# A change to a kernel

A Trainium2 kernel in Tile for eight cores. Each change is traced through the code before it is run; then its result is given, and at the end why.

## The inputs

From the reference program:

~~~python
D_MODEL = 1024
BATCH = 1
SEQ = 2048
DEPTH = 1
CHUNK = 64
POOL_WIDTH = D_MODEL // 2
POOL_WINDOWS = (2, 4, 8, 16)
N_POOL_GROUPS = len(POOL_WINDOWS)
POOL_GROUP = POOL_WIDTH // N_POOL_GROUPS
SB_WIDTH = D_MODEL - POOL_WIDTH
SB_HEAD_DIM = 64
SB_HEADS = SB_WIDTH // SB_HEAD_DIM
Q_BLOCK = 128
D_FF = 4 * D_MODEL
PLE_DIM = 256
IN_WIDTH = POOL_WIDTH + 3 * SB_WIDTH
EPS = 1e-6
kernel_name = "hybrid_pool_stickbreaking_block"
_drawn_inputs = setup_float32
def setup_float32(seed: int = 0) -> dict:
    key = jax.random.key(0)
    ks = jax.random.split(key, 20)
    f32 = jnp.float32
    def nrm(k, shape, fan_in):
        return jax.random.normal(k, shape, f32) * (fan_in ** -0.5)
    def gain(k, shape):
        return 1.0 + 0.05 * jax.random.normal(k, shape, f32)
    return {
        "x": jax.random.normal(ks[0], (BATCH, SEQ, D_MODEL), f32),
        "p": jax.random.normal(ks[1], (DEPTH, BATCH, SEQ, PLE_DIM), f32),
        "g_mix_pre": gain(ks[2], (DEPTH, D_MODEL)),
        "w_in": nrm(ks[3], (DEPTH, D_MODEL, IN_WIDTH), D_MODEL),
        "w_pool": nrm(ks[4], (DEPTH, N_POOL_GROUPS, POOL_GROUP, POOL_GROUP), POOL_GROUP),
        "pool_scale": gain(ks[5], (DEPTH, POOL_WIDTH)),
        "g_sb": gain(ks[6], (DEPTH, SB_WIDTH)),
        "w_out": nrm(ks[7], (DEPTH, D_MODEL, D_MODEL), D_MODEL),
        "g_mix_post": gain(ks[8], (DEPTH, D_MODEL)),
        "g_mlp_pre": gain(ks[9], (DEPTH, D_MODEL)),
        "w_up": nrm(ks[10], (DEPTH, D_MODEL, D_FF), D_MODEL),
        "w_down": nrm(ks[11], (DEPTH, D_FF, D_MODEL), D_FF),
        "g_mlp_post": gain(ks[12], (DEPTH, D_MODEL)),
        "w_ple_gate": nrm(ks[13], (DEPTH, D_MODEL, D_MODEL), D_MODEL),
        "w_ple_proj": nrm(ks[14], (DEPTH, PLE_DIM, D_MODEL), PLE_DIM),
        "g_ple": gain(ks[15], (DEPTH, D_MODEL)),
    }
def setup_float32(seed=0):
    import zlib
    import numpy as np
    out = dict(_drawn_inputs(seed))
    spreads = {}
    factors = {}
    for name, (base, spread) in spreads.items():
        noise = np.random.default_rng([zlib.crc32(name.encode()), seed]).standard_normal(out[name].shape)
        drawn = base * np.exp(spread * noise) if base else spread * noise
        out[name] = __import__('jax').numpy.asarray(drawn.astype(out[name].dtype))
    for name, factor in factors.items():
        out[name] = (out[name] * factor).astype(out[name].dtype)
    return out
def setup_inputs():
    return {k: jnp.asarray(v).astype(jnp.bfloat16) for k, v in setup_float32(0).items()}
~~~

## The kernel

This version passes the check below.

~~~python
import numpy as np
import ml_dtypes
import concourse.bass as bass
from concourse import mybir
BF = mybir.dt.bfloat16
F32 = mybir.dt.float32
AF = mybir.ActivationFunctionType
ALU = mybir.AluOpType
GROUPS = [list(range(8))]
EPS = 1e-6
WINDOWS = (2, 4, 8, 16)
def input_shard_spec():
    return {}
def _tables():
    stat = np.zeros((128, 256), np.float32)
    stat[:, :128] = np.eye(128)
    t = np.arange(128)
    stat[:, 128:] = np.where(t[None, :] < t[:, None], 0.0, -30000.0)
    i = np.arange(128)
    own = np.zeros((8, 128, 4, 128), np.float32)
    halo = np.zeros((8, 32, 2, 4, 128), np.float32)
    d = i[None, :] - i[:, None]
    hd = i[None, :] - (np.arange(16)[:, None] - 16)
    for r in range(8):
        for g, w in enumerate(WINDOWS):
            cnt = np.minimum(128 * r + i + 1, w)[None, :]
            own[r, :, g] = np.where((d >= 0) & (d < w), 1.0 / cnt, 0.0) - (d == 0)
            if r > 0:
                halo[r, :16, 0, g] = np.where(hd < w, 1.0 / w, 0.0)
            halo[r, 16:, 1, g] = np.where(hd < w, 1.0 / w, 0.0)
    bf = ml_dtypes.bfloat16
    return stat.astype(bf), own.reshape(8, 128, 512).astype(bf), halo.reshape(8, 32, 1024).astype(bf)
def kernel(tc, ins, outs):
    nc = tc.nc
    x, p, out = ins["x"], ins["p"], outs[0]
    stat_np, own_np, halo_np = _tables()
    stat_d = nc.inline_tensor(stat_np, name="stat_tab")
    own_d = nc.inline_tensor(own_np, name="own_tab")
    halo_d = nc.inline_tensor(halo_np, name="halo_tab")
    pid = nc.sync.partition_id()
    from contextlib import ExitStack
    with ExitStack() as st:
        cst = st.enter_context(tc.sbuf_pool(name="cst", bufs=1))
        wk = st.enter_context(tc.sbuf_pool(name="wk", bufs=1))
        big = st.enter_context(tc.sbuf_pool(name="big", bufs=1))
        ps = st.enter_context(tc.psum_pool(name="ps", bufs=1))
        SLOT = 8192
        def place(slot, shape, dt, name, byte=0, bufs=1):
            return big.tile(shape, dt, name=name, tag=name, bufs=bufs, offset=slot * SLOT + byte)
        def psum(shape, dt, tag):
            bufs = {"z": 2, "tr": 1, "o": 1, "acc0": 1, "acc1": 1, "mm": 2}[tag]
            return ps.tile(shape, dt, name=tag, tag=tag, bufs=bufs)
        SY = mybir.DependencyInfo(mybir.DependencyClass.Sync, mybir.DependencyReason.DATA)
        def behind(load, inst):
            tc.add_manual_dep(load.ins, inst.ins.name, SY, reason="keeps the DMA queues short for an exchange")
        mh = cst.tile([128, 8], F32, name="mh")
        zero = cst.tile([128, 1], F32, name="zero")
        nc.gpsimd.memset(zero[:], 0.0)
        nc.gpsimd.memset(mh[:], -0.5)
        warm = cst.tile([128, 1], F32, name="warm")
        nc.scalar.activation(warm[:], zero[:], AF.Sigmoid)
        xt = [cst.tile([128, 1024], BF, name=f"x{T}") for T in range(2)]
        xh = place(4, [32, 1024], BF, "xh", 6144)
        for T in range(2):
            nc.sync.dma_start(out=xt[T][:], in_=x[0, bass.ds(pid * 128 + 1024 * T, 128), :])
        stat = cst.tile([128, 256], BF, name="stat")
        nc.scalar.dma_start(out=stat[:], in_=stat_d[:, :])
        ident = stat[:, 0:128]
        dmask = stat[:, 128:256]
        grow = cst.tile([24, 128], BF, name="grow")
        nc.scalar.dma_start(out=grow[0:8, :], in_=ins["g_mix_pre"][0].rearrange("(k p) -> k p", p=128))
        nc.scalar.dma_start(out=grow[8:16, :], in_=ins["g_mlp_pre"][0].rearrange("(k p) -> k p", p=128))
        nc.scalar.dma_start(out=grow[16:20, :], in_=ins["g_sb"][0].rearrange("(k p) -> k p", p=128))
        nc.scalar.dma_start(out=grow[20:24, :], in_=ins["pool_scale"][0].rearrange("(k p) -> k p", p=128))
        w_in = ins["w_in"][0].rearrange("(k p) n -> p k n", p=128)
        w_up = ins["w_up"][0].rearrange("(k p) n -> p k n", p=128)
        w_dn = ins["w_down"][0].rearrange("(f j p) n -> f p j n", p=128, j=4)
        w_gt = ins["w_ple_gate"][0].rearrange("(k p) n -> p k n", p=128)
        win = []
        def load_win(lo, slot):
            w = place(slot, [128, 8, 512], BF, f"win{slot}")
            nc.sync.dma_start(out=w[:], in_=w_in[:, :, lo:lo + 512])
            win.append(w)
        load_win(512, 0)
        load_win(1024, 1)
        nc.sync.dma_start(out=xh[0:16, :], in_=x[0, bass.ds((pid * 128 + 2032) % 2048, 16), :])
        nc.sync.dma_start(out=xh[16:32, :], in_=x[0, bass.ds(pid * 128 + 1008, 16), :])
        load_win(1536, 2)
        load_win(0, 3)
        Mo = [place(7, [128, 512], BF, f"Mo{T}", 3072 + 1024 * T) for T in range(2)]
        Mh = place(7, [32, 2, 512], BF, "Mh", 5120)
        wpool = cst.tile([128, 4, 128], BF, name="wpool")
        pt = [place(4, [128, 256], BF, f"pt{T}", 4608 + 512 * T) for T in range(2)]
        wple = place(6, [128, 2, 1024], BF, "wple")
        gbc = {}
        gbc["g_ple"] = place(6, [128, 1024], BF, "gple", 4096)
        for n in ("g_mix_post", "g_mlp_post"):
            gbc[n] = cst.tile([128, 1024], BF, name=n)
        wout = place(8, [128, 8, 1024], BF, "wout")
        w_ot = ins["w_out"][0].rearrange("(k p) n -> p k n", p=128)
        def load(trig, out_, in_):
            d = nc.sync.dma_start(out=out_, in_=in_)
            if trig is not None:
                behind(d, trig)
        def load_pool(trig):
            load(trig, Mo[0][:], own_d[bass.ds(pid, 1), :, :].rearrange("o p c -> (o p) c"))
            load(None, Mo[1][:], own_d[1, :, :])
            load(None, Mh[:].rearrange("p a b -> p (a b)"), halo_d[bass.ds(pid, 1), :, :].rearrange("o p c -> (o p) c"))
            load(None, wpool[:], ins["w_pool"][0].rearrange("g c d -> c g d"))
        def load_ple(trig):
            for T in range(2):
                load(trig, pt[T][:], p[0, 0, bass.ds(pid * 128 + 1024 * T, 128), :])
            load(trig, wple[:], ins["w_ple_proj"][0].rearrange("(k p) n -> p k n", p=128))
            load_g("g_ple", trig)
        def load_g(n, trig):
            load(trig, gbc[n][:], ins[n][0, :].partition_broadcast(128))
        def load_wout(h, trig):
            ks = slice(4 * h, 4 * h + 4)
            load(trig, wout[:, ks, :], w_ot[:, ks, :])
        def load_up(fc, slot, nm="u", trig=None):
            w = place(slot, [128, 8, 512], BF, f"{nm}{fc}")
            d = nc.sync.dma_start(out=w[:], in_=w_up[:, :, fc * 512:(fc + 1) * 512])
            if trig is not None:
                behind(d, trig)
            return w
        def load_dn(fc, slot, nm="d", trig=None):
            w = place(slot, [128, 4, 1024], BF, f"{nm}{fc}")
            d = nc.sync.dma_start(out=w[:], in_=w_dn[fc])
            if trig is not None:
                behind(d, trig)
            return w
        def load_gt(n, slot, trig=None):
            w = place(slot, [128, 8, 512], BF, f"gt{n}")
            d = nc.sync.dma_start(out=w[:], in_=w_gt[:, :, n * 512:(n + 1) * 512])
            if trig is not None:
                behind(d, trig)
            return w
        rqk = [cst.tile([128, 8, 2, 128], BF, name=f"rqk{T}") for T in range(2)]
        rv = [cst.tile([128, 8, 64], BF, name=f"rv{T}") for T in range(2)]
        ro = [cst.tile([128, 8, 64], BF, name=f"ro{T}") for T in range(2)]
        def rsq(ms, w=1, scale2=None):
            rs = wk.tile([128, 8], F32, name="rs", tag="rs", bufs=6)[0:ms.shape[0], 0:w]
            nc.gpsimd.tensor_scalar(out=rs, in0=ms, scalar1=EPS, scalar2=None, op0=ALU.add)
            nc.gpsimd.tensor_tensor(out=rs, in0=rs, in1=mh[0:ms.shape[0], 0:w], op=ALU.pow)
            return rs
        def square(src, n, scale, ms):
            junk = wk.tile([128, 1024], BF, name="junk", tag="junk", bufs=1)
            nc.scalar.activation(junk[0:src.shape[0], 0:n], src, AF.Square, scale=scale, accum_out=ms)
        def msq():
            return wk.tile([128, 2], F32, name="ms", tag="ms", bufs=6)
        hnT = place(4, [128, 8, 288], BF, "hnT")
        hh = place(7, [128, 8, 32], BF, "hh", 7168)
        mqk = [place(5, [64, 8, 2, 128], BF, f"mqk{T}", 4096 * T) for T in range(2)]
        mv = [place(6, [128, 8, 64], BF, f"mv{T}", 6144 + 1024 * T) for T in range(2)]
        gT = cst.tile([128, 24], F32, name="gT")
        def norm(src, P):
            ms = msq()
            square(src, 1024, 1.0 / 32, ms[0:P, 0:1])
            rs = rsq(ms[0:P, 0:1])
            hn = wk.tile([128, 1024], BF, name="hn", tag="hn", bufs=2)
            nc.vector.tensor_scalar(out=hn[0:P, :], in0=src, scalar1=rs, scalar2=None, op0=ALU.mult)
            return hn
        def halo_T():
            dd["h"] = norm_T(hnH, 32, [], "mm")
        def halo_evac():
            nc.vector.tensor_tensor(out=hh[:], in0=dd["h"][:, :, 0:32], in1=gT[:, 0:8].unsqueeze(2).to_broadcast([128, 8, 32]), op=ALU.mult)
        def norm_T(hn, P, dst, tag="tr"):
            tp = psum([128, 8, 128], BF, tag)
            for k in range(8):
                nc.tensor.transpose(tp[:, k, 0:P], hn[0:P, k * 128:(k + 1) * 128], ident[0:P, 0:P])
            for (lo, n, d) in dst:
                nc.vector.tensor_tensor(out=d, in0=tp[:, :, lo:lo + n], in1=gT[:, 0:8].unsqueeze(2).to_broadcast([128, 8, n]), op=ALU.mult)
            return tp
        colA = (16, 160)
        dd = {}
        def qk(T, c):
            c0 = colA[T]
            q4 = psum([128, 4, 128], F32, "mm")
            for h in range(4):
                for k in range(8):
                    nc.tensor.matmul(q4[:, h, :], lhsT=win[c][:, k, h * 128:(h + 1) * 128], rhs=hnT[:, k, c0:c0 + 128], start=(k == 0), stop=(k == 7))
            dd["qk", T, c] = q4
        def qk_evac(T, c):
            q4 = dd["qk", T, c]
            mv_ = mqk[T][:, :, c, :].rearrange("p (j g) t -> p g j t", g=2)
            nc.vector.tensor_copy(mv_[:, 0], q4[0:64])
            nc.scalar.copy(mv_[:, 1], q4[64:128])
        def vproj(T):
            c0 = colA[T]
            v = psum([128, 512], F32, "mm")
            for k in range(8):
                nc.tensor.matmul(v[:], lhsT=hnT[:, k, c0:c0 + 128], rhs=win[2][:, k, :], start=(k == 0), stop=(k == 7))
            dd["v", T] = v
        def v_evac(T):
            v = dd["v", T]
            nc.vector.tensor_copy(mv[T][:], v[:].rearrange("p (h c) -> p h c", h=8))
        om = [cst.tile([128, 8, 64], BF, name=f"om{T}") for T in range(2)]
        def send_qk(cc, T, sem):
            i1 = cc.remote_dma_broadcast_einops(rqk[T][0:64].rearrange("p s c t -> p s (c t)"), mqk[T][:].rearrange("p s c t -> p s (c t)"), remote_sem=sem, rearrange="R p S f -> S p R f")
            cc.wait_inc(sem, i1, acquire=[rqk[T][:]])
        def send_v(cc, T, sem):
            i2 = cc.remote_dma_broadcast_einops(rv[T][:], mv[T][:], remote_sem=sem, rearrange="R p S f -> S p R f")
            cc.wait_inc(sem, i2, acquire=[rv[T][:]])
        def send_o(cc, T, sem):
            i2 = cc.remote_dma_broadcast_einops(ro[T][:], om[T][:], remote_sem=sem, rearrange="R p S f -> S p R f")
            cc.wait_inc(sem, i2, acquire=[ro[T][:]])
        class Piece:
            pass
        def attention(after):
            pieces = []
            for T in range(2):
                for r in reversed(range(8)):
                    blk = Piece()
                    blk.R = blk.o = None
                    lst = [(T, r + 1)] + ([(0, 8)] if T else [])
                    for pi, (Tk, nb) in enumerate(lst):
                        q = Piece()
                        q.blk, q.T, q.r, q.Tk, q.nb = blk, T, r, Tk, nb
                        q.first, q.last = pi == 0, pi == len(lst) - 1
                        pieces.append(q)
            osm = [wk.tile([128, 8, 64], F32, name=f"os{T}", tag="os", bufs=1) for T in range(1)] * 2
            mso = [cst.tile([128, 8], F32, name=f"mso{T}") for T in range(2)]
            def Z(q):
                blk, n = q.blk, q.nb * 128
                R = q.R = wk.tile([128, 1025], F32, name="R", tag="R", bufs=4)
                if q.first:
                    nc.gpsimd.memset(R[:, n:n + 1], 1.0)
                for c0 in reversed(range(0, q.nb, 4)):
                    c1 = min(c0 + 4, q.nb)
                    z = psum([128, 512], F32, "z")
                    w = (c1 - c0) * 128
                    has = q.first and c1 == q.nb
                    nc.tensor.matmul(z[:, 0:w], lhsT=rqk[q.T][:, q.r, 0, :], rhs=rqk[q.Tk][:, c0:c1, 1, :], start=True, stop=not has)
                    if has:
                        nc.tensor.matmul(z[:, w - 128:w], lhsT=ident, rhs=dmask, start=False, stop=True)
                    nc.scalar.activation(R[:, c0 * 128:c0 * 128 + w], z[:, 0:w], AF.Sigmoid, scale=-0.125)
            def S(q):
                R, n = q.R, q.nb * 128
                if not q.first:
                    nc.vector.tensor_copy(R[:, n:n + 1], q.blk.R[:, 0:1])
                rv_ = R[:, 0:n][:, ::-1]
                nc.vector.tensor_tensor_scan(out=rv_, data0=rv_, data1=zero[:].to_broadcast([128, n]), initial=1.0 if q.first else R[:, n:n + 1], op0=ALU.mult, op1=ALU.add)
                q.blk.R = R
                q.a = wk.tile([128, 1024], BF, name="a", tag="a", bufs=4)
                nc.gpsimd.tensor_tensor(out=q.a[:, 0:n], in0=R[:, 1:n + 1], in1=R[:, 0:n], op=ALU.subtract)
            def TR(q):
                tp = psum([128, 8, 128], BF, "tr")
                for j in range(q.nb):
                    nc.tensor.transpose(tp[:, j, :], q.a[:, j * 128:(j + 1) * 128], ident)
                q.aT = wk.tile([128, 8, 128], BF, name="aT", tag="aT", bufs=2)
                nc.scalar.copy(q.aT[:, 0:q.nb, :], tp[:, 0:q.nb, :])
            ends = ({4: 8, 1: 4, 0: 1}, {4: 8, 1: 4, 0: 1})
            cur = {}
            def AV(q):
                T, r = q.T, q.r
                if q.first and (r == 7 or r + 1 in ends[T]):
                    cur["o"] = psum([128, 4, 64], F32, "o")
                    cur["lo"] = max(lo for lo in ends[T] if lo <= r)
                o, lo = cur["o"], cur["lo"]
                for j in range(q.nb):
                    nc.tensor.matmul(o[:, r - lo, :], lhsT=q.aT[:, j, :], rhs=rv[q.Tk][:, j, :], start=q.first and j == 0, stop=q.last and j == q.nb - 1)
                q.o = o
            def batch(q):
                return q.last and q.r in ends[q.T]
            def N1(q):
                lo, hi = q.r, ends[q.T][q.r]
                nc.vector.tensor_copy(osm[q.T][:, lo:hi, :], q.o[:, 0:hi - lo, :])
            def N2(q):
                for r in range(q.r, ends[q.T][q.r]):
                    square(osm[q.T][:, r, :], 64, 0.125, mso[q.T][:, r:r + 1])
            def N3(q):
                lo, hi = q.r, ends[q.T][q.r]
                q.rs = rsq(mso[q.T][:, lo:hi], hi - lo)
            def N4(q):
                lo, hi = q.r, ends[q.T][q.r]
                nc.vector.tensor_tensor(out=om[q.T][:, lo:hi, :], in0=osm[q.T][:, lo:hi, :], in1=q.rs.unsqueeze(2).to_broadcast([128, hi - lo, 64]), op=ALU.mult)
                if q.r == 0:
                    after(q.T)
            steps, nA = [], None
            N, LA = len(pieces), 3
            def add(cost, f, i):
                if 0 <= i < N:
                    steps.append((cost * pieces[i].nb, lambda: f(pieces[i])))
            def late(f, i):
                if 0 <= i < N and batch(pieces[i]):
                    steps.append((0, lambda: f(pieces[i])))
            for j in range(LA):
                add(128, Z, j)
                add(0, S, j)
            for i in range(N + 2):
                add(128, Z, i + LA)
                late(N2, i - 2)
                add(128, TR, i)
                late(N3, i - 2)
                add(0, S, i + LA)
                late(N4, i - 2)
                if 0 <= i - 2 and pieces[i - 2].T == 0 and pieces[i - 2].r == 0:
                    nA = len(steps)
                add(64, AV, i - 1)
                late(N1, i - 1)
            return steps, nA
        ypT = cst.tile([128, 4, 256], BF, name="ypT")
        us = [place(7, [128, 512], BF, f"us{T}", 1024 * T) for T in range(2)] + [place(7, [32, 512], BF, "ush", 2048)]
        def u_proj(b):
            lo, n = ((16, 128), (160, 128), None)[b] or (0, 32)
            u = psum([128, 512], F32, "mm")
            for k in range(8):
                l = hnT[:, k, lo:lo + n] if b < 2 else hh[:, k, :]
                nc.tensor.matmul(u[0:n, :], lhsT=l, rhs=win[3][:, k, :], start=(k == 0), stop=(k == 7))
            dd["u", b] = u[0:n, :]
        def u_evac(b):
            nc.scalar.copy(us[b][:], dd["u", b])
        def pool_win(T):
            d = psum([128, 4, 128], F32, "mm")
            for g in range(4):
                cs = slice(g * 128, (g + 1) * 128)
                nc.tensor.matmul(d[:, g, :], lhsT=us[T][:, cs], rhs=Mo[T][:, cs], start=True, stop=False)
                nc.tensor.matmul(d[:, g, :], lhsT=us[2][:, cs], rhs=Mh[:, T, cs], start=False, stop=True)
            dd["d", T] = d
        def pool_evac(T):
            d = dd["d", T]
            dd[T] = wk.tile([128, 4, 128], BF, name="dpool", tag="dpool", bufs=2)
            nc.vector.tensor_copy(dd[T][:], d[:])
        def pool_mm(T):
            y = psum([128, 4, 128], F32, "mm")
            for g in range(4):
                nc.tensor.matmul(y[:, g, :], lhsT=wpool[:, g, :], rhs=dd[T][:, g, :], start=True, stop=True)
            dd["y", T] = y
        def y_evac(T):
            y = dd["y", T]
            nc.vector.tensor_tensor(out=ypT[:, :, T * 128:(T + 1) * 128], in0=y[:], in1=gT[:, 20:24].unsqueeze(2).to_broadcast([128, 4, 128]), op=ALU.mult)
        H = (slice(0, 512), slice(512, 1024))
        e = [cst.tile([128, 1024], BF, name=f"e{T}") for T in range(2)]
        pTs = {}
        def ple_T(T):
            tp = psum([128, 2, 128], BF, "mm")
            for k in range(2):
                nc.tensor.transpose(tp[:, k, :], pt[T][:, k * 128:(k + 1) * 128], ident)
            dd["p", T] = tp
        def ple_T_evac(T):
            tp = dd["p", T]
            pT = place((4, 7)[T], [128, 2, 128], BF, f"pT{T}", (5632, 7680)[T])
            nc.vector.tensor_copy(pT[:], tp[:])
            pTs[T] = pT
        def ple_mm(T):
            pe = [psum([128, 512], F32, f"acc{n}") for n in range(2)]
            ms = msq()
            for n in range(2):
                for k in range(2):
                    nc.tensor.matmul(pe[n][:], lhsT=pTs[T][:, k, :], rhs=wple[:, k, H[n]], start=(k == 0), stop=(k == 1))
            dd["pe", T] = pe, ms
        def ple_sq(T):
            pe, ms = dd["pe", T]
            for n in range(2):
                square(pe[n][:], 512, 1.0 / 32, ms[:, n:n + 1])
        def ple_rs(T):
            pe, ms = dd["pe", T]
            nc.gpsimd.tensor_tensor(out=ms[:, 0:1], in0=ms[:, 0:1], in1=ms[:, 1:2], op=ALU.add)
            dd["prs", T] = rsq(ms[:, 0:1])
        def ple_e(T):
            pe, ms = dd["pe", T]
            rs = dd["prs", T]
            for n in range(2):
                nc.vector.scalar_tensor_tensor(out=e[T][:, H[n]], in0=pe[n][:], scalar=rs, in1=gbc["g_ple"][:, H[n]], op0=ALU.mult, op1=ALU.mult)
        ht = [cst.tile([128, 1024], F32, name=f"h{T}") for T in range(2)]
        srs = [cst.tile([128, 1], F32, name=f"srs{T}") for T in range(2)]
        state = [Piece(), Piece()]
        def resid(T, acc, ms, g, base, s=None):
            c = Piece()
            def r1():
                c.m1 = wk.tile([128, 1], F32, name="m1", tag="m1", bufs=4)
                nc.vector.tensor_scalar(out=c.m1[:], in0=ms[:, 1:2], scalar1=ms[:, 0:1], scalar2=1.0, op0=ALU.add, op1=ALU.mult)
                if s is not None:
                    nc.vector.tensor_scalar(out=c.m1[:], in0=c.m1[:], scalar1=s, scalar2=s, op0=ALU.mult, op1=ALU.mult)
                c.rs = rsq(c.m1[:])
            def r2():
                if s is not None:
                    rs2 = wk.tile([128, 1], F32, name="m1", tag="m1", bufs=4)
                    nc.vector.tensor_mul(rs2[:], c.rs, s)
                    c.rs = rs2[:]
                state[T].hb = wk.tile([128, 1024], BF, name="hn", tag="hn", bufs=2)
                for n in range(2):
                    tmp = wk.tile([128, 512], F32, name="tmp", tag="tmp", bufs=2)
                    nc.vector.scalar_tensor_tensor(out=tmp[:], in0=acc[n][:], scalar=c.rs, in1=gbc[g][:, H[n]], op0=ALU.mult, op1=ALU.mult)
                    nc.vector.tensor_add(ht[T][:, H[n]], tmp[:], base[:, H[n]])
            def r3():
                for n in range(2):
                    nc.scalar.copy(state[T].hb[:, H[n]], ht[T][:, H[n]])
            return r1, r2, r3
        def tpose(T, gcol=None):
            hb = state[T].hb
            hT = wk.tile([128, 8, 128], BF, name="h2T", tag="h2T", bufs=2)
            for n in range(2):
                tp = psum([128, 8, 128], BF, ("tr", "mm")[n])
                for k in range(4):
                    nc.tensor.transpose(tp[:, k, :], hb[:, (4 * n + k) * 128:(4 * n + k + 1) * 128], ident)
                ks = slice(4 * n, 4 * n + 4)
                if gcol is None:
                    if n == 0:
                        nc.scalar.copy(hT[:, ks, :], tp[:, 0:4, :])
                    else:
                        nc.vector.tensor_copy(hT[:, ks, :], tp[:, 0:4, :])
                else:
                    nc.vector.tensor_tensor(out=hT[:, ks, :], in0=tp[:, 0:4, :], in1=gT[:, gcol + 4 * n:gcol + 4 * n + 4].unsqueeze(2).to_broadcast([128, 4, 128]), op=ALU.mult)
            state[T].hT = hT
        def mix_steps(T):
            s = state[T]
            def ys():
                tp = s.tp = psum([128, 4, 128], BF, "mm")
                rof = ro[T][:].rearrange("p h c -> p (h c)")
                for k in range(4):
                    nc.tensor.transpose(tp[:, k, :], rof[:, k * 128:(k + 1) * 128], ident)
            def ys_evac():
                tp = s.tp
                s.ysT = wk.tile([128, 4, 128], BF, name="ysT", tag="ysT")
                nc.vector.tensor_tensor(out=s.ysT[:], in0=tp[:], in1=gT[:, 16:20].unsqueeze(2).to_broadcast([128, 4, 128]), op=ALU.mult)
            def half(n):
                if n == 0:
                    s.acc = [psum([128, 512], F32, (f"acc{n}", "z")[T]) for n in range(2)]
                    s.ms = msq()
                for k in range(8):
                    l = ypT[:, k, T * 128:(T + 1) * 128] if k < 4 else s.ysT[:, k - 4, :]
                    nc.tensor.matmul(s.acc[n][:], lhsT=l, rhs=wout[:, k, H[n]], start=(k == 0), stop=(k == 7))
                square(s.acc[n][:], 512, 1.0 / 32, s.ms[:, n:n + 1])
                if n == 1:
                    s.r = resid(T, s.acc, s.ms, "g_mix_post", xt[T])
            def scale():
                ms = msq()
                square(ht[T][:], 1024, 1.0 / 32, ms[:, 0:1])
                s.ms2 = ms
            def scale2():
                ms = s.ms2
                nc.gpsimd.tensor_scalar(out=srs[T][:], in0=ms[:, 0:1], scalar1=EPS, scalar2=None, op0=ALU.add)
                nc.gpsimd.tensor_tensor(out=srs[T][:], in0=srs[T][:], in1=mh[:, 1:2], op=ALU.pow)
            return [(512, ys), (800, None), (0, ys_evac), (4096, lambda: half(0)), (4096, lambda: half(1)), (1200, None), (0, lambda: s.r[0]()), (1200, None),
                    (0, lambda: s.r[1]()), (3500, None), (0, lambda: s.r[2]()), (2000, None), (0, scale), (3000, None), (0, scale2)]
        def mlp_steps(T, order, weights):
            s = state[T]
            steps = [(1024, lambda: tpose(T, 8))]
            ms_, ts_ = {}, {}
            def up(i, half):
                fc = order[i]
                wu = weights[fc][0]
                if half == 0:
                    ms_[i] = psum([128, 4, 128], F32, "mm")
                m = ms_[i]
                for j in (0, 1) if half == 0 else (2, 3):
                    for k in range(8):
                        nc.tensor.matmul(m[:, j, :], lhsT=wu[:, k, j * 128:(j + 1) * 128], rhs=s.hT[:, k, :], start=(k == 0), stop=(k == 7))
            def act(i):
                    m = ms_[i]
                    r_ = wk.tile([128, 4, 128], BF, name="relu", tag="relu", bufs=2)
                    nc.scalar.activation(r_[:], m[:], AF.Relu)
                    ts_[i] = wk.tile([128, 4, 128], BF, name="mT", tag="mT", bufs=3)
                    nc.vector.tensor_mul(ts_[i][:], r_[:], r_[:])
            def down(i, half):
                fc = order[i]
                wd = weights[fc][1]
                last = i == len(order) - 1
                if i == 0 and half == 0:
                    s.acc = [psum([128, 512], F32, f"acc{n}") for n in range(2)]
                    s.ms = msq()
                pairs = [(j, half) for j in range(4)] if last else [(j, n) for j in (2 * half, 2 * half + 1) for n in range(2)]
                for j, n in pairs:
                    nc.tensor.matmul(s.acc[n][:], lhsT=ts_[i][:, j, :], rhs=wd[:, j, H[n]], start=(i == 0 and j == 0), stop=(last and j == 3))
                if last:
                    square(s.acc[half][:], 512, 1.0 / 32, s.ms[:, half:half + 1])
                    if half == 1:
                        s.r = resid(T, s.acc, s.ms, "g_mlp_post", ht[T], s=srs[T][:])
            n = len(order)
            for i in range(n + 1):
                for half in range(2):
                    if i < n:
                        steps.append((2048, lambda i=i, half=half: up(i, half)))
                if i < n:
                    steps.append((0, lambda i=i: act(i)))
                for half in range(2):
                    if i >= 1:
                        steps.append((2048, lambda i=i, half=half: down(i - 1, half)))
            steps += [(1200, None), (0, lambda: s.r[0]()), (1200, None), (0, lambda: s.r[1]()), (3500, None), (0, lambda: s.r[2]())]
            return steps
        ob = [[cst.tile([128, 512], BF, name=f"ob0{n}") for n in range(2)], [place(12 + n, [128, 512], BF, f"ob1{n}") for n in range(2)]]
        def gate_steps(T, wg, after):
            s = state[T]
            def g_(n):
                g = psum([128, 512], F32, "mm")
                for k in range(8):
                    nc.tensor.matmul(g[:], lhsT=s.hT[:, k, :], rhs=wg[n][:, k, :], start=(k == 0), stop=(k == 7))
                gs = wk.tile([128, 512], BF, name="gs", tag="gs", bufs=2)
                nc.scalar.activation(gs[:], g[:], AF.Sigmoid)
                nc.vector.tensor_mul(gs[:], gs[:], e[T][:, H[n]])
                nc.vector.tensor_add(ob[T][n][:], gs[:], ht[T][:, H[n]])
                after(n)
            return [(1024, lambda: tpose(T)), (4096, lambda: g_(0)), (4096, lambda: g_(1))]
        def merge(*tracks):
            items = []
            for ti, (steps, lo, hi) in enumerate(tracks):
                tot = sum(c for c, _ in steps) or 1
                acc = 0
                for i, (c, f) in enumerate(steps):
                    items.append((lo + (hi - lo) * acc / tot, ti, i, f))
                    acc += c
            items.sort(key=lambda t: t[:3])
            for it in items:
                if it[3] is not None:
                    it[3]()
        E_ = mybir.EngineType
        st.enter_context(tc.manual_schedule(engines={E_.PE, E_.Activation, E_.DVE, E_.Pool, E_.SP}))
        hnA = norm(xt[0][:], 128)
        hnB = norm(xt[1][:], 128)
        for T in range(2):
            nc.gpsimd.memset(rqk[T][64:128, :, :, :], 0.0)
        gp = psum([128, 24], BF, "tr")
        nc.tensor.transpose(gp[:], grow[:], ident[0:24, 0:24])
        nc.vector.tensor_copy(gT[:], gp[:])
        norm_T(hnA, 128, [(0, 128, hnT[:, :, 16:144])])
        cm = tc.collective(replica_groups=GROUPS, sems=4, shared_outs=[rqk[0][:], rqk[1][:], rv[0][:], rv[1][:]])
        cc1 = cm.__enter__()
        qk(0, 0)
        qk_evac(0, 0)
        norm_T(hnB, 128, [(0, 128, hnT[:, :, 160:288])])
        qk(0, 1)
        qk_evac(0, 1)
        send_qk(cc1, 0, cc1.sems[0])
        hnH = norm(xh[:], 32)
        vproj(0)
        v_evac(0)
        send_v(cc1, 0, cc1.sems[1])
        load_pool(cc1.last_trigger)
        load_g("g_mix_post", None)
        load_g("g_mlp_post", None)
        load_wout(0, None)
        W = {}
        box = {}
        def e1b(which):
            if which == 0:
                send_qk(cc1, 1, cc1.sems[2])
            else:
                send_v(cc1, 1, cc1.sems[3])
                trig = cc1.last_trigger
                cm.__exit__(None, None, None)
                load_wout(1, trig)
                W[0] = (load_up(0, 10), None)
        def open_e2():
            box["cm"] = tc.collective(replica_groups=GROUPS, sems=2, shared_outs=[ro[0][:], ro[1][:]])
            box["cc"] = box["cm"].__enter__()
        def e2(T):
            cc = box["cc"]
            send_o(cc, T, cc.sems[T])
            trig = cc.last_trigger
            if T == 0:
                W[0] = (W[0][0], load_dn(0, 11, trig=trig))
                W[1] = (load_up(1, 12), load_dn(1, 13))
                load_ple(None)
                W[2] = (load_up(2, 0), load_dn(2, 1))
                W[3] = (load_up(3, 2), load_dn(3, 3))
            else:
                box["trig"] = trig
                box["cm"].__exit__(None, None, None)
        steps, nA = attention(e2)
        G = (400, None)
        L = lambda f, *a: (0, lambda: f(*a))
        P = lambda c, f, *a: (c, lambda: f(*a))
        fill = [P(4096, qk, 1, 0), L(qk_evac, 1, 0), P(4096, qk, 1, 1), L(qk_evac, 1, 1), G, L(e1b, 0), P(4096, vproj, 1), L(v_evac, 1), G, L(e1b, 1), P(512, halo_T), P(4096, u_proj, 0), L(halo_evac), P(4096, u_proj, 1), L(u_evac, 0), P(4096, u_proj, 2), L(u_evac, 1), G, L(u_evac, 2),
                P(1024, pool_win, 0), G, P(1024, pool_win, 1), L(pool_evac, 0), G, L(pool_evac, 1), P(512, pool_mm, 0), P(512, pool_mm, 1), L(y_evac, 0), G, L(y_evac, 1)]
        merge((steps[:nA], 0, 1), (fill, -0.05, 1.0), ([(0, open_e2)], 0.75, 0.75))
        def late(k):
            if k == "u6":
                W[6] = (load_up(6, 10), load_dn(6, 11))
            elif k == "u7":
                W[7] = (load_up(7, 12), load_dn(7, 13))
        m_ = mlp_steps(0, list(range(8)), W)
        m_.insert(1 + 3 + 5, (0, lambda: late("u6")))
        m_.insert(1 + 3 + 5 + 1 + 5, (0, lambda: late("u7")))
        tailA = mix_steps(0)
        tailB = mix_steps(1)
        PT = [P(512, ple_T, 0), P(512, ple_T, 1), G, L(ple_T_evac, 0), L(ple_T_evac, 1), G, P(2048, ple_mm, 0), G, L(ple_sq, 0), G, L(ple_rs, 0), G, G, L(ple_e, 0), P(2048, ple_mm, 1), G, L(ple_sq, 1), G, L(ple_rs, 1), G, G, L(ple_e, 1)]
        def load5():
            W[4] = (load_up(4, 4), load_dn(4, 5))
            W[5] = (load_up(5, 6), load_dn(5, 7))
        PT.append((0, load5))
        chainA = m_[-6:]
        m_ = m_[:-6]
        merge((steps[nA:], 0, 1), (tailA, 0.08, 0.27), (PT, 0.2, 0.32), (m_, 0.25, 1.25), (tailB, 1.05, 1.22))
        wg = [load_gt(n, n, trig=box["trig"]) for n in range(2)]
        gA = gate_steps(0, wg, lambda n: None)
        WB = dict(W)
        WB[0] = (load_up(0, 8, "ru"), load_dn(0, 9, "rd"))
        mB = mlp_steps(1, [7, 6, 5, 4, 3, 0, 1, 2], WB)
        def run(lst):
            for c, f in lst:
                if f is not None:
                    f()
        r1, r2, r3 = chainA[1], chainA[3], chainA[5]
        run([mB[0], r1, mB[1], r2, mB[2], mB[3], mB[4], r3, mB[5], mB[6], gA[0], mB[7], gA[1], mB[8]])
        WB[1] = (load_up(1, 12, "ru"), load_dn(1, 13, "rd"))
        run([mB[9], gA[2]] + mB[10:14])
        WB[2] = (load_up(2, 10, "ru"), load_dn(2, 11, "rd"))
        run(mB[14:29])
        gat = [[place(4, [128, 8, 512], BF, "gatA0"), place(5, [128, 8, 512], BF, "gatA1")], [place(6, [128, 8, 512], BF, "gatB0"), place(7, [128, 8, 512], BF, "gatB1")]]
        def send_out(cc, T, n, sem):
            i2 = cc.remote_dma_broadcast_einops(gat[T][n][:], ob[T][n][:], remote_sem=sem, repeat="R p f -> S p R f")
            cc.wait_inc(sem, i2, acquire=[gat[T][n][:]])
            nc.sync.dma_start(out=out[0, T * 1024:(T + 1) * 1024, H[n]].rearrange("(r p) c -> p r c", p=128), in_=gat[T][n][:])
        with tc.collective(replica_groups=GROUPS, sems=4, shared_outs=[gat[T][n][:] for T in range(2) for n in range(2)]) as cc:
            for n in range(2):
                send_out(cc, 0, n, cc.sems[n])
            run(mB[29:])
            run(gate_steps(1, wg, lambda n: send_out(cc, 1, n, cc.sems[2 + n])))
~~~

## The check

Each version is built for the chip and then run in the instruction-level simulator with its race detector on. The run must end, and the outputs must be finite and agree with the reference within bounds. A version can fail by a data race, a semaphore race, a deadlock, NaN or inf, wrong values, a read of memory that it has not written, or a refusal by the build. The simulator fills memory that was never written with NaN and refuses most reads of bytes that still belong to an earlier tile. Tile gives a tile its slot at its first write; tiles of one tag take their slots in the order in which the code first writes them, while other ready work may be reordered; a deadlock over slots is found when the kernel is built.

## Change 1, to the kernel above

~~~diff
--- before.py
+++ after.py
@@ -287,17 +287,29 @@
             for j in range(LA):
                 add(128, Z, j)
                 add(0, S, j)
-            for i in range(N + 2):
+            for i in range(N + 1):
                 add(128, Z, i + LA)
-                late(N2, i - 2)
+                late(N2, i - 2) if i != 9 else None
                 add(128, TR, i)
-                late(N3, i - 2)
-                add(0, S, i + LA)
-                late(N4, i - 2)
-                if 0 <= i - 2 and pieces[i - 2].T == 0 and pieces[i - 2].r == 0:
+                late(N3, i - 2) if i != 9 else None
+                if i == 7:
+                    add(64, AV, 6)
+                    steps.append((200, None))
+                    add(64, AV, 7)
+                    for f in (N1, N2, N3, N4):
+                        late(f, 7)
                     nA = len(steps)
-                add(64, AV, i - 1)
-                late(N1, i - 1)
+                    add(0, S, 9)
+                    add(0, S, 10)
+                    continue
+                if i != 6:
+                    add(0, S, i + LA)
+                late(N4, i - 2) if i != 9 else None
+                if i != 8:
+                    add(64, AV, i - 1)
+                    late(N1, i - 1)
+            for f in (N2, N3, N4):
+                late(f, N - 1)
             return steps, nA
         ypT = cst.tile([128, 4, 256], BF, name="ypT")
         us = [place(7, [128, 512], BF, f"us{T}", 1024 * T) for T in range(2)] + [place(7, [32, 512], BF, "ush", 2048)]
@@ -540,6 +552,7 @@
                 trig = cc1.last_trigger
                 cm.__exit__(None, None, None)
                 load_wout(1, trig)
+                load_ple(None)
                 W[0] = (load_up(0, 10), None)
         def open_e2():
             box["cm"] = tc.collective(replica_groups=GROUPS, sems=2, shared_outs=[ro[0][:], ro[1][:]])
@@ -551,7 +564,6 @@
             if T == 0:
                 W[0] = (W[0][0], load_dn(0, 11, trig=trig))
                 W[1] = (load_up(1, 12), load_dn(1, 13))
-                load_ple(None)
                 W[2] = (load_up(2, 0), load_dn(2, 1))
                 W[3] = (load_up(3, 2), load_dn(3, 3))
             else:
@@ -561,9 +573,9 @@
         G = (400, None)
         L = lambda f, *a: (0, lambda: f(*a))
         P = lambda c, f, *a: (c, lambda: f(*a))
-        fill = [P(4096, qk, 1, 0), L(qk_evac, 1, 0), P(4096, qk, 1, 1), L(qk_evac, 1, 1), G, L(e1b, 0), P(4096, vproj, 1), L(v_evac, 1), G, L(e1b, 1), P(512, halo_T), P(4096, u_proj, 0), L(halo_evac), P(4096, u_proj, 1), L(u_evac, 0), P(4096, u_proj, 2), L(u_evac, 1), G, L(u_evac, 2),
-                P(1024, pool_win, 0), G, P(1024, pool_win, 1), L(pool_evac, 0), G, L(pool_evac, 1), P(512, pool_mm, 0), P(512, pool_mm, 1), L(y_evac, 0), G, L(y_evac, 1)]
-        merge((steps[:nA], 0, 1), (fill, -0.05, 1.0), ([(0, open_e2)], 0.75, 0.75))
+        fill = [P(4096, qk, 1, 0), L(qk_evac, 1, 0), P(4096, qk, 1, 1), L(qk_evac, 1, 1), G, L(e1b, 0), P(4096, vproj, 1), L(v_evac, 1), G, L(e1b, 1), P(512, halo_T), P(4096, u_proj, 0), L(halo_evac), P(4096, u_proj, 1), L(u_evac, 0)]
+        fillB = [P(4096, u_proj, 2), L(u_evac, 1), G, L(u_evac, 2), P(1024, pool_win, 0), G, P(1024, pool_win, 1), L(pool_evac, 0), G, L(pool_evac, 1), P(512, pool_mm, 0), P(512, pool_mm, 1), L(y_evac, 0), G, L(y_evac, 1)]
+        merge((steps[:nA], 0, 1), (fill, -0.05, 0.95), ([(0, open_e2)], 0.75, 0.75))
         def late(k):
             if k == "u6":
                 W[6] = (load_up(6, 10), load_dn(6, 11))
@@ -581,7 +593,7 @@
         PT.append((0, load5))
         chainA = m_[-6:]
         m_ = m_[:-6]
-        merge((steps[nA:], 0, 1), (tailA, 0.08, 0.27), (PT, 0.2, 0.32), (m_, 0.25, 1.25), (tailB, 1.05, 1.22))
+        merge((steps[nA:], 0, 1), (fillB, 0.0, 0.09), (tailA, 0.1, 0.3), (PT, 0.19, 0.3), (m_, 0.26, 1.3), (tailB, 1.06, 1.27))
         wg = [load_gt(n, n, trig=box["trig"]) for n in range(2)]
         gA = gate_steps(0, wg, lambda n: None)
         WB = dict(W)
~~~

### Trace

1. The hunks in order:
- `attention`, loop header: N + 2 becomes N + 1 trips. Trips 6 to 9 are special-cased, touching S, AV, N1 to N4, `nA`, PSUM tags "o" and "tr", tags R, a, aT, "os", and tiles `om`, `mso`.
- After the loop: N2, N3, N4 for piece N-1.
- `e1b(1)`: gains `load_ple(None)`, which writes pt (slot 4), wple and gple (slot 6).
- `e2(0)`: loses `load_ple(None)`.
- `fill` is cut after `L(u_evac, 0)`. The rest becomes `fillB`, and fill's range becomes -0.05 to 0.95. Tags "mm"; slots 3 and 7.
- Second merge: fillB at 0.0 to 0.09; tailA, PT, m_ and tailB shifted. Tags "mm", acc0, acc1.

2. Piece numbers. T = 0 gives pieces 0 to 7 with r = 7 to 0 and nb = 8 to 1. T = 1 gives two pieces per r, numbers 8 to 23, so N = 24. `ends` is `{4: 8, 1: 4, 0: 1}`, so `batch` holds for pieces 3 (r=4), 6 (r=1) and 7 (r=0) in T = 0. In T = 1 it holds for 15, 21 and 23.

3. Z, S, TR, AV coverage.
- S: 0 to 2 come first, trips 0 to 5 give 3 to 8, trip 7 gives 9 and 10, and trip 8 onward gives 11 to 23. Trip 6 skips 9. The order 8, 9, 10, 11 keeps `q.blk.R` valid.
- AV: trips 1 to 6 give 0 to 5, trip 7 gives 6 and 7, trip 8 gives none, and trips 9 to 24 give 8 to 23. All are present once.
- Rings: R has 4 buffers. Z(11) in trip 8 reuses R(7), last read by S(7) in trip 4. a(11) reuses a(7), read by TR(7) in trip 7. aT(7) reuses aT(5), read by AV(5) in trip 6. No ring closes on itself.

4. Does every batch keep its N1 to N4?
- Piece 3: N1 in trip 4; N2, N3, N4 in trip 5.
- Piece 7: trip 7 runs `for f in (N1, N2, N3, N4): late(f, 7)`, and trip 9 skips its ordinary N2 to N4. Complete.
- Piece 23: N1 in trip 24, the rest after the loop. Complete.
- Piece 6: N1(6) belongs to `late(N1, i - 1)` at i = 7. That trip ends in `continue` before that line, and the explicit list names only piece 7. No other trip has i - 1 = 6. N1(6) is never appended.
- N2(6), N3(6), N4(6) still run, in trip 8, where i - 2 = 6. That is after `nA`.

5. What the missing N1(6) leaves. It would run `nc.vector.tensor_copy(osm[q.T][:, lo:hi, :], ...)` with lo = 1, hi = 4. N1(3) writes osm rows 4 to 7 and N1(7) row 0. Rows 1 to 3 of osm have no writer in the T = 0 pass. AV(7) then takes a fresh "o" tile, since r + 1 = 1 is in `ends`, and the PSUM result for r = 1 to 3 is dropped. The "os" tag has one buffer and one tile, so no earlier tile supplies those rows.

6. What is sent. N4(7) has `q.r == 0` and calls `after(q.T)`, which is e2(0), so `send_o` reads all of `om[0]`, [128, 8, 64]. Its writers before that are N4(3) for rows 4 to 7 and N4(7) for row 0. Rows 1 to 3 would come from N4(6), which is written only in trip 8, after the send. `om[0]` is a `cst` tile with its own bytes, so rows 1 to 3 hold the simulator's NaN fill when sent.

7. Does the NaN reach an output? `ro[0]` is transposed in `ys`, and ysT feeds `half(n)`, whose matmuls sum over all features. Every core sends the same three rows unwritten, so the NaN enters the accumulators, the squares, `ht[0]` and the output. Separately, N2(6) squares the unwritten osm rows in trip 8, and N4(6) multiplies them into om[0]. Both routes are fixed by the program order, whatever the timing.

8. `load_ple` moved earlier. hnT fills slot 4 bytes 0 to 4607 (8 × 288 × 2), pt fills 4608 to 5631, and xh starts at 6144. wple fills slot 6 to 4095, gple to 6143, and mv starts at 6144. There is no overlap with hnT, which is still being read.

9. Slot 3 and fillB. e2(0) now traces `load_dn(3, 3)` into slot 3 before u_proj(2) in fillB reads `win[3]`. Could the overwrite win, or a cycle form? Tile's release of win3 depends on all its accessors, u_proj(2) included, so the SP queue holds d3 until PE has read. u_proj(2) needs hh, win[3] and an "mm" slot, none of them from a later SP load. No cycle shows in the printed lines.

10. e2 opening. Fill's cost is 21792 and e1b(1) lies at 13088, position -0.05 + 0.60 = 0.55. `open_e2` is at 0.75 and N4(7) at 1.0. `cm.__exit__` precedes the second collective. steps[:nA] costs 14664 and Z(8) starts at 10112, position 0.69, after e1b(0) at about 0.34. This closes.

11. acc0 and acc1. tailA costs 20404 and its r[1] begins at 11904, position 0.217. PT costs 9120 and ple_mm(0) is at 1824, position 0.212, so PE now meets ple_mm(0) before r[1] is traced. Does DVE need later PE work to reach r[1]? Scaled to the attention cost 29056, the window is 6160 to 6296. Only S(13) at 6272 falls on DVE there. Its Z(13) began at 4352, so it is already issued on PE. DVE reaches r[1], the banks free, and no deadlock follows.

12. fillB ends at 0.09 with y_evac(1), and the first mix matmul that reads ypT starts after 0.1. u_proj(2) takes the "mm" slot of u(0), evacuated in fill. pool_win(0) takes that of u(1), evacuated just before. Both close.

13. Weighing. The dropped N1(6), with om[0] rows 1 to 3 sent unwritten, is certain on every schedule. The reordering of slot 3 and of the acc banks closes by releases. The cause is a never-written read, but the stated simulator fills such bytes with NaN and refuses only bytes of an earlier tile, so the forecast is NaN on the way to the output. A direct report of the unwritten read is the nearest alternative.

Verdict before the run: it produces NaN or inf (chance of passing: 3 in 100).

### Result

The version read memory that it had not written, or went out of bounds.

~~~text
concourse.bass_interp.WorkerFailure: Worker process crashed during simulation: 4 (exit code 1), 5 (exit code 1), 6 (exit code 1), 8 (exit code 1)
Worker 4 raised RuntimeError: Attempt to read data for sbuf tensor os0_321 (id: 70) accessed memory that's uninitialized
(The other workers' errors are in this exception's `raised`, and on stderr.)
~~~

## Trying a fix

Step 4 found it: N1(6) is never appended. The message's `os0_321` is the "os" tile, likely read by N2(6) at unwritten rows 1 to 3. As step 6 adds, N2 to N4 of piece 6 must also precede N4(7), whose send reads `om[0]`.

~~~diff
--- before.py
+++ after.py
@@ -290,9 +290,11 @@
             for i in range(N + 1):
                 add(128, Z, i + LA)
-                late(N2, i - 2) if i != 9 else None
+                late(N2, i - 2) if i not in (8, 9) else None
                 add(128, TR, i)
-                late(N3, i - 2) if i != 9 else None
+                late(N3, i - 2) if i not in (8, 9) else None
                 if i == 7:
                     add(64, AV, 6)
+                    for f in (N1, N2, N3, N4):
+                        late(f, 6)
                     steps.append((200, None))
                     add(64, AV, 7)
@@ -305,5 +307,5 @@
                 if i != 6:
                     add(0, S, i + LA)
-                late(N4, i - 2) if i != 9 else None
+                late(N4, i - 2) if i not in (8, 9) else None
                 if i != 8:
                     add(64, AV, i - 1)
~~~

Piece 6 now copies rows 1 to 3 out of the single "o" buffer before AV(7) takes it, and finishes `om[0]` before N4(7) sends it. Trip 8 no longer repeats that work. The added steps cost 0, so merge positions stand, and none of them waits for AV(7). The failing version was already built, so the orders over slot 3 and the acc banks closed there. A race or a value error hidden behind the first fault remains the main risk. Chance of passing: 88 in 100.

The patched version passed the check.

The pass bears out the missing N1(6) as the cause and shows that no second fault stops the check. By the code, N1(6) must come before N1(7), which needs AV(7) and so the single "o" buffer, while N2 to N4 of piece 6 need only come before the send; the patched version was not run on a chip. It cures the fault and keeps the change. It gives up only the spacing of piece 6's N2 to N4 over the steps of trip 8. The three trip 8 skips were not tested alone. No other printed batch lacks a call.

## Why change 1 failed

The deciding rule is in the check's own list: a read of memory that the version has not written can fail it, whatever value lies there.

What protected these lines before the change was the tail of trip 7, which reached `late(N1, i - 1)`; N4(6) followed in trip 8 and N4(7), with its send, in trip 9.

A chip would be harmed, by the code: `send_o` sends `om[0]` rows 1 to 3 before N4(6), and their attention results are never copied out of PSUM (not run).

The trace in hindsight. The forecast named NaN, while the run stopped on the uninitialized read, so the cause was found but the outcome missed. Step 4 decided the cause. Step 7 names the N2(6) read but ranks it behind the send. Its second route, N4(6) into `om[0]`, does not lead to an output: by the code `om[0]` is sent once, before that write, and is not read again.

False, step 13: "refuses only bytes of an earlier tile". The message shows a refusal of an uninitialized read in `os0_321`, a tile with no earlier holder.

The costs 21792, 14664, 20404, 9120 and 29056 recount correctly. The patched version keeps the slot 3, acc bank and `load_ple` changes, so those doubts are settled for the simulator. Whether the send of `om[0]` would itself be refused is not shown.

To carry over. When a loop trip is special-cased with `continue`, list every call its skipped tail would have made for each piece, and check that each later reader of a batch's rows still has its writer.
